# A change to a kernel

A Trainium2 kernel in Tile for eight cores. Each change is traced through the code before it is run; then its result is given, and at the end why.

## The inputs

From the reference program:

~~~python
D_MODEL = 1024
BATCH = 1
SEQ = 256
DEPTH = 2
N_A = DEPTH // 2
N_B = DEPTH - N_A
N_HEADS = 8
HEAD_DIM = D_MODEL // (2 * N_HEADS)
V_DIM = 2 * HEAD_DIM
CONV_WIDTH = 3
N_GROUPS = 4
EXPERTS_PER_GROUP = 4
N_EXPERTS = N_GROUPS * EXPERTS_PER_GROUP
TOP_K = 2
D_EXPERT = D_MODEL // 2
Q_BLOCK = 128
EPS = 1e-6
NEG_INF = -1e30
kernel_name = "yoco_shortconv_diffattn_hmoe_adaln"
_drawn_inputs = setup_float32
def setup_float32(seed: int = 0) -> dict:
    key = jax.random.key(0)
    ks = iter(jax.random.split(key, 40))
    D = D_MODEL
    f32 = jnp.float32
    def nrm(shape, s):
        return jax.random.normal(next(ks), shape, f32) * s
    return {
        "x": nrm((BATCH, SEQ, D), 1.0),
        "c": nrm((BATCH, D), 1.0),
        "mod_w": nrm((DEPTH, D, 6 * D), 0.5 * D ** -0.5),
        "mod_b": nrm((DEPTH, 6 * D), 0.02),
        "norm_mix_g": 1.0 + nrm((DEPTH, D), 0.02),
        "norm_ffn_g": 1.0 + nrm((DEPTH, D), 0.02),
        "conv_in_w": nrm((N_A, D, 3 * D), D ** -0.5),
        "conv_w": nrm((N_A, CONV_WIDTH, D), CONV_WIDTH ** -0.5),
        "conv_b": nrm((N_A, D), 0.02),
        "conv_out_w": nrm((N_A, D, D), D ** -0.5),
        "kv_mod_w": nrm((D, 2 * D), 0.5 * D ** -0.5),
        "kv_mod_b": nrm((2 * D,), 0.02),
        "kv_norm_g": 1.0 + nrm((D,), 0.02),
        "kv_w": nrm((D, 2 * D), D ** -0.5),
        "q_w": nrm((N_B, D, D), D ** -0.5),
        "lam_q1": nrm((N_B, HEAD_DIM), 0.1),
        "lam_k1": nrm((N_B, HEAD_DIM), 0.1),
        "lam_q2": nrm((N_B, HEAD_DIM), 0.1),
        "lam_k2": nrm((N_B, HEAD_DIM), 0.1),
        "subln_g": 1.0 + nrm((N_B, V_DIM), 0.02),
        "o_w": nrm((N_B, D, D), D ** -0.5),
        "router_group_w": nrm((DEPTH, D, N_GROUPS), D ** -0.5),
        "router_group_b": nrm((DEPTH, N_GROUPS), 0.01),
        "router_exp_w": nrm((DEPTH, D, N_EXPERTS), D ** -0.5),
        "router_exp_b": nrm((DEPTH, N_EXPERTS), 0.01),
        "exp_w1": nrm((DEPTH, N_EXPERTS, D, D_EXPERT), D ** -0.5),
        "exp_w3": nrm((DEPTH, N_EXPERTS, D, D_EXPERT), D ** -0.5),
        "exp_w2": nrm((DEPTH, N_EXPERTS, D_EXPERT, D), D_EXPERT ** -0.5),
        "final_norm_g": 1.0 + nrm((D,), 0.02),
    }
def setup_float32(seed=0):
    import zlib
    import numpy as np
    out = dict(_drawn_inputs(seed))
    spreads = {}
    factors = {'norm_mix_g': 3.212,
     'norm_ffn_g': 3.769,
     'conv_b': 6.073,
     'kv_mod_b': 5.704,
     'kv_norm_g': 8.0,
     'lam_q1': 4.506,
     'lam_k1': 5.762,
     'lam_q2': 4.751,
     'lam_k2': 8.0,
     'subln_g': 7.807,
     'router_group_b': 6.49,
     'router_exp_b': 7.587,
     'final_norm_g': 2.743}
    for name, (base, spread) in spreads.items():
        noise = np.random.default_rng([zlib.crc32(name.encode()), seed]).standard_normal(out[name].shape)
        drawn = base * np.exp(spread * noise) if base else spread * noise
        out[name] = __import__('jax').numpy.asarray(drawn.astype(out[name].dtype))
    for name, factor in factors.items():
        out[name] = (out[name] * factor).astype(out[name].dtype)
    return out
def setup_inputs():
    return {k: jnp.asarray(v).astype(jnp.bfloat16) for k, v in setup_float32(0).items()}
~~~

## The kernel

This version passes the check below. Parts that the changes do not touch are left out, as marked.

~~~python
import math
from concourse import mybir
import concourse.bass as bass
ALL = ("core_a", "core_b", "hbm")
G = [list(range(8))]
BF = mybir.dt.bfloat16
F32 = mybir.dt.float32
F16 = mybir.dt.float16
ALU = mybir.AluOpType
AF = mybir.ActivationFunctionType
AX = mybir.AxisListType
EPS = 1e-6
LAMBDA_INIT = 0.8 - 0.6 * math.exp(-0.3)
CAP = 64
LIM = CAP
YS = 16.0
def input_shard_spec():
    return {
        "kv_mod_w": (None, ALL),
        "kv_mod_b": (ALL,),
        "conv_w": (None, None, ALL),
        "conv_b": (None, ALL),
        "conv_out_w": (None, None, ALL),
        "q_w": (None, None, ALL),
        "o_w": (None, None, ALL),
        "router_group_w": (None, ALL, None),
        "router_exp_w": (None, ALL, None),
    }
def kernel(tc, ins, outs):
    nc = tc.nc
    V, S, P, T = nc.vector, nc.scalar, nc.gpsimd, nc.tensor
    import contextlib
    with contextlib.ExitStack() as st:
# ... lines 34 to 37 left out
        def sbt(shape, dt, name, tag=None):
            return sb.tile(shape, dt, name=name, tag=tag or name)
        def p1(shape, dt=F32):
            return ps.tile(shape, dt, name="b1", tag="b1", bufs=8)
        x_sb = wp.tile([128, 2, 1024], BF, name="x_sb")
        c_sb = wp.tile([128, 8], BF, name="c_sb")
        parA = wp.tile([36, 128], BF, name="parA")
        parB = wp.tile([17, 128], BF, name="parB")
        mbr = wp.tile([1, 1792], BF, name="mbr")
        lam4 = wp.tile([4, 64], BF, name="lam4")
        modwa = [wp.tile([128, 8, 256], BF, name=f"modwa{l}", tag="modwa") for l in range(2)]
        modwb = [wp.tile([128, 8, 512], BF, name=f"modwb{l}", tag="modwb") for l in range(2)]
        kvmw = wp.tile([128, 8, 256], BF, name="kvmw")
        ciw = wp.tile([128, 8, 3, 128], BF, name="ciw")
        cow = wp.tile([128, 8, 128], BF, name="cow")
        w1 = [[wp.tile([128, 8, 512], BF, name=f"w1_{l}{e}") for e in range(2)] for l in range(2)]
        w3 = [[wp.tile([128, 8, 512], BF, name=f"w3_{l}{e}") for e in range(2)] for l in range(2)]
        w2 = [[wp.tile([128, 4, 1024], BF, name=f"w2_{l}{e}") for e in range(2)] for l in range(2)]
        qw = wp.tile([128, 8, 128], BF, name="qw")
        kvw = wp.tile([128, 8, 2, 128], BF, name="kvw")
        ow = wp.tile([128, 8, 128], BF, name="ow")
# ... lines 59 to 62 left out
        mhalf = sbt([128, 2], F32, "mhalf")
# ... lines 64 to 66 left out
        pid = nc.partition_id()
        LAG = 2 * 128 * 8 * 512
        bulk = []
        gate = [None]
        def dep(ins_, on):
            tc.add_manual_dep(ins_.ins, on.ins.name, mybir.DependencyInfo(mybir.DependencyClass.Sync, mybir.DependencyReason.DATA), reason="load order")
        def load(out, in_):
            d = nc.sync.dma_start(out=out, in_=in_)
            ahead = 0
            for before, size in reversed(bulk):
                if ahead >= LAG // 2:
                    dep(d, before)
                    break
                ahead += size
            if gate[0] is not None:
                dep(d, gate[0])
                gate[0] = None
            bulk.append((d, out.free_size() * 128))
        def small(out, in_):
            nc.sync.dma_start(out=out, in_=in_)
        def rows(ap):
            return ap.rearrange("(k p) n -> p k n", p=128)
        def expert(n, l, e):
            return ins[n][l, bass.ds(e, 1)].rearrange("o k n -> (o k) n")
        def load_moda(l):
            load(modwa[l][:], ins["mod_w"][l, :, bass.ds(pid * 256, 256)].rearrange("(p k) n -> p k n", p=128))
        def load_modb(l):
            m = ins["mod_w"][l, :, bass.ds(pid * 512 + 2048, 512)].rearrange("(p k) n -> p k n", p=128)
            for h in range(2):
                load(modwb[l][:, h * 4 : (h + 1) * 4, :], m[:, h * 4 : (h + 1) * 4, :])
        def load_ciw(i, k0=0, k1=8):
            load(ciw[:, k0:k1, i, :], rows(ins["conv_in_w"][0, :, bass.ds(pid * 128 + 1024 * i, 128)])[:, k0:k1, :])
        def load_cow(k0, k1):
            load(cow[:, k0:k1, :], rows(ins["conv_out_w"][0])[:, k0:k1, :])
        def load_kv(i):
            load(kvw[:, :, i, :], rows(ins["kv_w"][:, bass.ds(pid * 128 + 1024 * i, 128)]))
        def load_up(l, e, pieces=range(4)):
            for i in pieces:
                t, n, h = ((w1, "exp_w1"), (w3, "exp_w3"))[i // 2] + (i % 2,)
                load(t[l][e][:, h * 4 : (h + 1) * 4, :], rows(expert(n, l, pid * 2 + e))[:, h * 4 : (h + 1) * 4, :])
        def load_up_rows(l, e, i, k0, k1):
            t, n = ((w1, "exp_w1"), (w3, "exp_w3"))[i]
            load(t[l][e][:, k0:k1, :], rows(expert(n, l, pid * 2 + e))[:, k0:k1, :])
        def load_down(l, e, pieces=range(2)):
            for h in pieces:
                load(w2[l][e][:, h * 2 : (h + 1) * 2, :], rows(expert("exp_w2", l, pid * 2 + e))[:, h * 2 : (h + 1) * 2, :])
        def load_down_cols(l, e, c0, c1):
            load(w2[l][e][:, :, c0:c1], rows(expert("exp_w2", l, pid * 2 + e))[:, :, c0:c1])
        def behind(ins_):
            gate[0] = ins_
        load_moda(0)
        load_ciw(1)
        load_ciw(2, 0, 4)
        S.dma_start(out=mbr[:, 0:256], in_=ins["mod_b"][0:1, bass.ds(pid * 256, 256)])
        S.dma_start(out=parA[0:16, :], in_=ins["norm_mix_g"].rearrange("l (j p) -> (l j) p", p=128))
        R_NM, R_CW, R_CB, R_NF = 0, 16, 19, 20
# ... lines 123 to 139 left out
        for l in range(2):
            lall = sbt([128, 9, 62], F32, f"lall{l}")
            V.memset(lall[:, 8, :], 0.0)
            V.memset(lall[:, 8, 20:21], EPS)
            V.memset(lall[:, 8, 41:42], EPS)
            lalls.append(lall)
        salls = []
        for l in range(2):
# ... lines 148 to 150 left out
        id_f = sbt([128, 128], F32, "id_f")
        P.affine_select(out=id_f[:], in_=ones_f[:], pattern=[[-1, 128]], compare_op=ALU.is_equal, fill=0.0, base=0, channel_multiplier=1)
        tri_f = sbt([128, 128], F32, "tri_f")
        P.affine_select(out=tri_f[:], in_=ones_f[:], pattern=[[1, 128]], compare_op=ALU.is_ge, fill=0.0, base=0, channel_multiplier=-1)
# ... lines 155 to 162 left out
        P.dma_start(out=parA[16:19, :], in_=ins["conv_w"][0])
        P.dma_start(out=parA[19:20, :], in_=ins["conv_b"][:, :])
        P.dma_start(out=parA[20:36, :], in_=ins["norm_ffn_g"].rearrange("l (j p) -> (l j) p", p=128))
        rw = wp.tile([128, 2, 20], BF, name="rw")
        rb = wp.tile([128, 2, 20], BF, name="rb")
# ... lines 168 to 172 left out
        V.tensor_copy(tri_b[:], tri_f[:])
        iota_b = sbt([128, CAP], BF, "iota_b")
        V.tensor_copy(iota_b[:], iota_i[:])
        xsq = sbt([128, 2, 1024], BF, "xsq", tag="g1")
        xss = sbt([128, 2], F32, "xss")
        ct = sbt([128, 8], F32, "ct")
        S.activation(ct[:], c_sb[:], AF.Tanh, scale=0.5)
        S.activation(xsq[:, 0, :], x_sb[:, 0, :], AF.Square, accum_out=xss[:, 0:1])
        S.dma_start(out=mbr[:, 256:768], in_=ins["mod_b"][0:1, bass.ds(pid * 512 + 2048, 512)])
        ct2 = sbt([128, 8], F32, "ct2")
        V.tensor_scalar(ct2[:], ct[:], 0.5, 0.5, op0=ALU.mult, op1=ALU.add)
        cf = sbt([128, 8], F32, "cf")
        V.tensor_mul(cf[:], ct2[:], c_sb[:])
# ... lines 186 to 189 left out
        def gemv(out, parts):
            tiles = [(w, b0, j) for w, b0, n in parts for j in range(n)]
            for i, (w, b0, j) in enumerate(tiles):
                T.matmul(out[:, i, :], mbr[:, b0 + j * 128 : b0 + (j + 1) * 128], one2[:], start=i == 0, stop=False)
            for h in range(2):
                for i, (w, b0, j) in enumerate(tiles):
                    for k in range(4 * h, 4 * h + 4):
                        T.matmul(out[:, i, :], w[:, k, j * 128 : (j + 1) * 128], cact[:, k, :], start=False, stop=k == 7 and i == len(tiles) - 1)
        def gather(pairs, inside=None):
            with tc.collective(replica_groups=G, shared_outs=[o for o, _ in pairs], sems=len(pairs)) as cc:
                if inside:
                    inside()
                for (o, i), sem in zip(pairs, cc.sems):
                    inc = cc.remote_dma_broadcast_einops(o, i, remote_sem=sem, repeat="R p f -> S p R f")
                    assert inc == 16
                for (o, i), sem in zip(pairs, cc.sems):
                    cc.wait_inc(sem, 16, acquire=[o])
        def warm(n):
            if not n:
                return
            wt = p1([128, 128])
            for _ in range(n):
                T.matmul(wt[:], ones_b[:], ones_b[:], start=True, stop=True)
        warm(34)
        xms = sbt([128, 2], F32, "xms")
        V.tensor_scalar(xms[:], xss[:], 1.0 / 1024, EPS, op0=ALU.mult, op1=ALU.add)
        xr = sbt([128, 2], F32, "xr")
        mp0 = p1([128, 2, 2])
        gemv(mp0, [(modwa[0], 0, 2)])
        warm(5)
        xo = sbt([128, 2, 128], BF, "xo")
        V.tensor_copy(xo[:], x_sb[:, :, bass.ds(pid * 128, 128)])
        m0s = sbt([128, 2], F32, "m0s")
        i_m0 = V.tensor_reduce(m0s[:], mp0[:], axis=AX.X, op=ALU.add)
        m0 = sbt([128, 8, 2], F32, "m0")
        gather([(m0[:], m0s[:])], lambda: P.tensor_tensor(xr[:], xms[:], mhalf[:], op=ALU.pow))
        behind(i_m0)
        load_ciw(2, 4, 8)
# ... lines 228 to 239 left out
        for q in range(4):
            for k in range(2):
                for t in range(2):
                    T.matmul(xtp[q][:, k, t * 128 : (t + 1) * 128], x_sb[:, t, (2 * q + k) * 128 : (2 * q + k + 1) * 128], xd[:, t, :], start=True, stop=True)
            (S.copy if q % 2 else V.tensor_copy)(xnT[:, 2 * q : 2 * q + 2, :], xtp[q][:])
        pt = p1([128, 36], BF)
        T.transpose(pt[:], parA[:], id_b[0:36, 0:36])
# ... lines 247 to 252 left out
        a0 = sbt([128, 8], F32, "a0")
        V.scalar_tensor_tensor(a0[:], m0f[:, 1, :], 1.0, fm[:, R_NM : R_NM + 8], op0=ALU.add, op1=ALU.mult)
        b0 = m0f[:, 0, :]
        warm(9)
        h0 = sbt([128, 8, 256], F16, "h0", tag="g3")
        for k in range(8):
            if k in (2, 6):
                S.activation(h0[:, k, :], xnT[:, k, :], AF.Identity, bias=b0[:, k : k + 1], scale=a0[:, k : k + 1])
            else:
                (P if k in (3, 7) else V).tensor_scalar(h0[:, k, :], xnT[:, k, :], a0[:, k : k + 1], b0[:, k : k + 1], op0=ALU.mult, op1=ALU.add)
        cwd = sbt([128, 3, 128], F16, "cwd")
        for w in range(3):
# ... lines 265 to 268 left out
        def late_params_a():
# ... lines 270 to 274 left out
            V.tensor_copy(fmB[:], ptb[:])
            V.tensor_copy(gown[:, 2:3], fmB[:, bass.ds(pid + 9, 1)])
            gsub = sbt([128, 1], F32, "gsub")
            V.tensor_scalar(gsub[:], fmB[:, 8:9], 1.0 - LAMBDA_INIT, None, op0=ALU.mult)
# ... lines 279 to 283 left out
        def late_params_b():
            lsp = p1([128, 2])
            T.matmul(lsp[:], ones_f[0:64, :], L1["lt"][:], start=True, stop=True)
            le = sbt([128, 2], F32, "le")
            S.activation(le[:], lsp[:], AF.Exp)
            neglam = sbt([128, 1], F32, "neglam")
            V.scalar_tensor_tensor(neglam[:], le[:, 1:2], -LAMBDA_INIT, le[:, 0:1], op0=ALU.add, op1=ALU.subtract)
            L1.update(neglam=neglam)
        up = [p1([128, 256]) for _ in range(3)]
# ... lines 293 to 296 left out
        cg = sbt([128, 256], F32, "cg")
        S.activation(cg[:], up[1][:], AF.Copy, scale=1.0 / YS)
        V.tensor_mul(z[:, 2:258], up[2][:], cg[:])
        bg = sbt([128, 256], F32, "bg", tag="zc")
# ... lines 301 to 304 left out
        yc = sbt([128, 256], F16, "yc")
        i_yc = V.scalar_tensor_tensor(yc[:], fir[:], cbs[:], bg[:], op0=ALU.add, op1=ALU.mult)
        mp0b = p1([128, 4, 2])
        gemv(mp0b, [(modwb[0], 256, 4)])
        m0b = sbt([128, 4], F32, "m0b")
        V.tensor_reduce(m0b[:], mp0b[:], axis=AX.X, op=ALU.add)
        ya = sbt([128, 8, 256], F16, "ya", tag="g4")
        m0ball = sbt([128, 8, 4], F32, "m0ball")
# ... lines 313 to 317 left out
        load_up_rows(0, 0, 0, 6, 8)
        warm(40)
        e16s = sbt([16, 8], BF, "e16s")
        V.tensor_add(e16s[:], id_b[0:16, 0:8], id_b[0:16, 8:16])
        e16 = sbt([16, 8, 128], BF, "e16")
        V.tensor_copy(e16[:], e16s[:].unsqueeze(2).broadcast_to([16, 8, 128]))
        slope = sbt([128, 1], F32, "slope")
        V.tensor_copy(slope[:], slopes[:, bass.ds(pid, 1)])
        alibi, dfs = [], []
        for qt in range(2):
# ... lines 328 to 332 left out
        for i, r in enumerate((R_NF, R_NF + 8)):
            V.tensor_copy(gown[:, i : i + 1], fm[:, bass.ds(pid + r, 1)])
        xT = sbt([128, 256], F32, "xT0", tag="x3T")
        V.tensor_copy(xT[:], xop[:])
# ... lines 337 to 341 left out
        def own_columns(l, mb):
            own = sbt([128, 4], F32, f"own{l}")
            mc = sbt([128, 4, 8], F32, f"mc{l}")
            V.tensor_copy(mc[:].rearrange("p v k -> p (v k)").rearrange("p (r j) -> p r j", j=4), mb)
            V.tensor_copy(own[:], mc[:, :, bass.ds(pid, 1)].rearrange("p v o -> p (v o)"))
            L1[f"mc{l}"] = mc
            return own
        def ffn_params(l, own):
            arow = sbt([128, 1], F32, f"arow{l}")
            V.scalar_tensor_tensor(arow[:], own[:, 2:3], 1.0, gown[:, l : l + 1], op0=ALU.add, op1=ALU.mult)
            rws = sbt([128, 20], F32, f"rws{l}")
            V.tensor_scalar(rws[:], rw[:, l, :], arow[:], None, op0=ALU.mult)
            return arow, rws
        def ffn_shift(l, own):
            mc = L1[f"mc{l}"]
            def early():
                rf = rfs[l]
                cp = p1([128, 20])
                T.matmul(cp[:], own[:, 1:2].broadcast_to([128, 128]), rf[:], start=True, stop=True)
                lsb = sbt([128, 62], F32, f"lsb{l}")
                V.tensor_copy(lsb[:, 42:62], cp[:])
                return lsb
            def late(evac):
                bhl = sbt([128, 2, 8], BF, f"bhl{l}")
                V.tensor_copy(bhl[:, 0, :], mc[:, 1, :])
                V.tensor_sub(bhl[:, 1, :], mc[:, 1, :], bhl[:, 0, :])
                bp = p1([16, 128], BF)
                T.transpose(bp[:], bhl[:].rearrange("p a k -> p (a k)"), id_b[:])
                bT = sbt([16, 128], BF, f"bT{l}")
                evac()
                V.tensor_copy(bT[:], bp[:])
                return bT
            return early, late
        def project(allx, w):
            pp = p1([128, 256])
            for k in range(8):
                T.matmul(pp[:], w[:, k, :], allx[:, k, 0:256], start=k == 0, stop=k == 7)
            return pp
        def residual(pp, gate_ap, xold, name):
            xnew = sbt([128, 256], F32, name)
            V.scalar_tensor_tensor(xnew[:], pp[:], gate_ap, xold[:], op0=ALU.mult, op1=ALU.add)
            return xnew
        def overflow(l, xT, own, xall, pos, rstd, cwb):
            wu = w1[l][0], w3[l][0]
            wd = w2[l][0]
# ... lines 387 to 403 left out
            with tc.For_i(0, 16, 1) as e:
                for t_, n in ((wu[0], "exp_w1"), (wu[1], "exp_w3")):
                    nc.sync.dma_start(out=t_[:], in_=rows(expert(n, l, e)))
                nc.sync.dma_start(out=wd[:, :, 0:128], in_=rows(expert("exp_w2", l, e)[:, bass.ds(pid * 128, 128)]))
                V.tensor_scalar(pr[:], pos[:, :, bass.ds(e, 1)].rearrange("p t o -> p (t o)"), float(-LIM), None, op0=ALU.add)
                V.tensor_mul(cwe[:], cwb[:, :, bass.ds(e, 1)].rearrange("p t o -> p (t o)"), rstd[:])
                with tc.For_i(0, (256 - LIM + CAP - 1) // CAP, 1):
                    for t in range(2):
                        V.tensor_scalar(so[:, t, :], iota_b[:], pr[:, t : t + 1], rstd[:, t : t + 1], op0=ALU.is_equal, op1=ALU.mult)
                        V.tensor_scalar(sx[:, t, :], iota_b[:], pr[:, t : t + 1], cwe[:, t : t + 1], op0=ALU.is_equal, op1=ALU.mult)
                    V.tensor_scalar(pr[:], pr[:], float(-CAP), None, op0=ALU.add)
                    for q in range(2):
                        tkp = pb[q][0:CAP, :].rearrange("p (k f) -> p k f", k=4)
# ... lines 417 to 419 left out
                    for k in range(8):
                        T.transpose(hpo[:, k, :], tok[:, k, :], id_h[0:CAP, 0:CAP])
                    V.tensor_tensor(ho[:], hpo, shift, op=ALU.add)
                    hpair = []
                    for i, w in enumerate(wu):
# ... lines 425 to 427 left out
                        hpair.append(h_)
                    S.activation(tho[:], hpair[0], AF.Tanh, scale=0.5)
                    V.scalar_tensor_tensor(go[:], tho[:], 1.0, hpair[0], op0=ALU.add, op1=ALU.mult)
                    V.tensor_mul(hido[:], go[:], hpair[1])
                    for j in range(4):
                        T.transpose(htp[:, j, :], hido[:, j * 128 : (j + 1) * 128], id_b[0:CAP, 0:CAP])
                    V.tensor_copy(hidt[:], htp)
                    yo_ = pb[3][0:CAP, 0:128]
                    for j in range(4):
                        T.matmul(yo_, hidt[:, j, :], wd[:, j, 0:128], start=j == 0, stop=j == 3)
                    V.tensor_copy(yo[:], yo_)
                    for t in range(2):
                        T.transpose(tpo[:, t * 128 : (t + 1) * 128], sx[:, t, :], id_b[:])
                    V.tensor_copy(sco[:], tpo)
                    opo = pb[2][:, 0:256]
                    T.matmul(opo, yo[:], sco[:], start=True, stop=True)
                    V.scalar_tensor_tensor(xT[:], opo, own[:, 3:4], xT[:], op0=ALU.mult, op1=ALU.add)
        def moe(l, xT, fp, x_loads, y_loads, pool_loads, after_a2a, ride=None, after_combine=lambda: None):
            own, arow, rws, shift_early, shift_late = fp
            sq = sbt([128, 256], BF, f"sq{l}", tag="m_sq")
            S.activation(sq[:], xT[:], AF.Square, scale=1.0 / 32)
            xa = sbt([128, 256], BF, f"xa{l}", tag="m_xa")
            V.tensor_scalar(xa[:], xT[:], arow[:], None, op0=ALU.mult)
            lsb = shift_early()
            lp = p1([128, 42])
            T.matmul(lp[:, 0:20], xT[:, 0:128], rws[:], start=True, stop=True)
            T.matmul(lp[:, 21:41], xT[:, 128:256], rws[:], start=True, stop=True)
            for t in range(2):
                T.matmul(lp[:, t * 21 + 20 : t * 21 + 21], sq[:, t * 128 : (t + 1) * 128], ones_b[:, 0:1], start=True, stop=True)
            xp = p1([128, 256], BF)
            for t in range(2):
                T.transpose(xp[:, t * 128 : (t + 1) * 128], xa[:, t * 128 : (t + 1) * 128], id_b[:])
            bT = shift_late(lambda: V.tensor_copy(lsb[:, 0:42], lp[:]))
            xb = sbt([128, 256], BF, f"xb{l}", tag="m_xb")
            i_xb = S.copy(xb[:], xp[:])
            lall = lalls[l]
            V.tensor_copy(lall[:, 8, 42:62], rb[:, l, :])
            xall = sbt([128, 8, 256], BF, f"xall{l}", tag="g1")
            gather([(lall[:, 0:8, :], lsb[:]), (xall[:], xb[:])])
            behind(i_xb)
            x_loads()
            hp = [p1([128, 2, 128]) for _ in range(4)]
            for k in range(8):
                T.matmul(hp[k // 2][:, k % 2, :], bT[:], e16[:, k, :], start=k % 2 == 0, stop=False)
            warm(24)
            lg = sbt([128, 62], F32, f"lg{l}", tag="m_lg")
            V.tensor_reduce(lg[:], lall[:].rearrange("p r f -> p f r"), axis=AX.X, op=ALU.add)
            lv = lg[:, 0:42].rearrange("p (t f) -> p t f", t=2)
            rstd = sbt([128, 2], F32, f"rstd{l}", tag="m_rstd")
            P.tensor_tensor(rstd[:], lv[:, :, 20:21].rearrange("p t o -> p (t o)"), mhalf[:], op=ALU.pow)
            lo = sbt([128, 2, 20], F32, f"lo{l}", tag="m_lo")
            for t in range(2):
                V.scalar_tensor_tensor(lo[:, t, :], lv[:, t, 0:20], rstd[:, t : t + 1], lg[:, 42:62], op0=ALU.mult, op1=ALU.add)
            gmax = sbt([128, 2], F32, f"gmax{l}", tag="m_gmax")
            V.tensor_reduce(gmax[:], lo[:, :, 0:4], axis=AX.X, op=ALU.max)
            pen = sbt([128, 2, 4], F32, f"pen{l}", tag="m_pen")
            V.tensor_tensor(pen[:], lo[:, :, 0:4], gmax[:].unsqueeze(2).broadcast_to([128, 2, 4]), op=ALU.is_lt)
            em = sbt([128, 2, 16], F32, f"em{l}", tag="m_em")
            for t in range(2):
                V.scalar_tensor_tensor(
                    em[:, t, :].rearrange("p (g e) -> p g e", g=4),
                    pen[:, t, :].unsqueeze(2).broadcast_to([128, 4, 4]),
                    -1e30,
                    lo[:, t, 4:20].rearrange("p (g e) -> p g e", g=4),
                    op0=ALU.mult,
                    op1=ALU.add,
                )
            top = sbt([128, 2, 8], F32, f"top{l}", tag="m_top")
            for t in range(2):
                V.max(out=top[:, t, :], in_=em[:, t, :])
            mask = sbt([128, 2, 16], BF, f"mask{l}", tag="m_mask")
            V.tensor_tensor(mask[:], em[:], top[:, :, 1:2].broadcast_to([128, 2, 16]), op=ALU.is_ge)
            rk = p1([128, 2, 16])
            T.matmul(rk[:, 0, :], tri_b[:], mask[:, 0, :], start=True, stop=True)
            T.matmul(rk[:, 1, :], ones_b[:], mask[:, 0, :], start=True, stop=False)
            T.matmul(rk[:, 1, :], tri_b[:], mask[:, 1, :], start=False, stop=True)
            warm(11)
            pos = sbt([128, 2, 16], F32, f"pos{l}", tag="m_pos")
            V.tensor_mul(pos[:], rk[:], mask[:])
            most = sbt([128, 1], mybir.dt.int32, f"most{l}")
            sel = sbt([128, 2, 2, CAP], F16, f"sel{l}", tag="m_sel")
            pown = sbt([128, 2, 2], F32, f"pown{l}", tag="m_pown")
            V.tensor_copy(pown[:], pos[:, :, bass.ds(pid * 2, 2)])
            for t in range(2):
                for e in range(2):
                    V.tensor_scalar(sel[:, t, e, :], iota_b[:], pown[:, t, e : e + 1], rstd[:, t : t + 1], op0=ALU.is_equal, op1=ALU.mult)
            gd = sbt([128, 2, 4], F32, f"gd{l}", tag="m_gd")
            V.tensor_reduce(most[:], rk[:, 1, :], axis=AX.X, op=ALU.max)
            ed = sbt([128, 2, 16], F32, f"ed{l}", tag="m_ed")
            dd = sbt([128, 2], F32, f"dd{l}", tag="m_dd")
            P.tensor_tensor(dd[:], top[:, :, 1:2].rearrange("p t o -> p (t o)"), top[:, :, 0:1].rearrange("p t o -> p (t o)"), op=ALU.subtract)
            for t in range(2):
                P.tensor_scalar(gd[:, t, :], lo[:, t, 0:4], gmax[:, t : t + 1], None, op0=ALU.subtract)
            for t in range(2):
                P.tensor_scalar(ed[:, t, :], em[:, t, :], top[:, t, 0:1], None, op0=ALU.subtract)
            de = sbt([128, 2], F32, f"de{l}", tag="m_de")
            S.activation(de[:], dd[:], AF.Exp)
            ge = sbt([128, 2, 4], F32, f"ge{l}", tag="m_ge")
            dg = sbt([128, 2], F32, f"dg{l}", tag="m_dg")
            for t in range(2):
                S.activation(ge[:, t, :], gd[:, t, :], AF.Exp, accum_out=dg[:, t : t + 1])
            ee = sbt([128, 2, 16], F32, f"ee{l}", tag="m_ee")
            S.activation(ee[:], ed[:], AF.Exp)
            P.tensor_scalar(de[:], de[:], 2.0, 2.0, op0=ALU.mult, op1=ALU.add)
            P.tensor_mul(dg[:], dg[:], rstd[:])
            P.tensor_mul(dg[:], dg[:], de[:])
            rd = sbt([128, 2], F32, f"rd{l}", tag="m_rd")
            P.tensor_tensor(rd[:], dg[:], mone[:], op=ALU.pow)
            em2 = sbt([128, 2, 16], F32, f"em2{l}", tag="m_em2")
            P.tensor_mul(em2[:], ee[:], mask[:])
            cwb = sbt([128, 2, 16], BF, f"cwb{l}", tag="m_cwb")
            P.tensor_mul(cwb[:], em2[:], rd[:].unsqueeze(2).broadcast_to([128, 2, 16]))
            pool_loads()
            hg = sbt([128, 8, 128], BF, f"hg{l}", tag="m_hg")
            selv = sel[:].rearrange("p t e c -> p t (e c)")
            for k in range(8):
                for t in range(2):
                    T.matmul(hp[k // 2][:, k % 2, :], xall[:, k, t * 128 : (t + 1) * 128], selv[:, t, :], start=False, stop=t == 1 and k % 2 == 1)
            for i in range(4):
                (V.tensor_copy if i % 2 else S.copy)(hg[:, 2 * i : 2 * i + 2, :], hp[i][:])
            sw = sbt([128, 2, 16, CAP], BF, f"sw{l}", tag="g3")
            def build_sw(t):
                V.tensor_tensor(
                    sw[:, t],
                    iota_b[:].unsqueeze(1).broadcast_to([128, 16, CAP]),
                    pos[:, t, :].unsqueeze(2).broadcast_to([128, 16, CAP]),
                    op=ALU.is_equal,
                )
            sc = sbt([128, 8, 256], BF, f"sc{l}", tag="g4")
            ys = sbt([128, 8, 128], BF, f"ys{l}", tag="m_ys")
            hids = {}
            hh = {}
            def up_mm(e, w):
                h_ = p1([128, 4, CAP])
                for k0 in (0, 4):
                    for j in range(4):
                        for k in range(k0, k0 + 4):
                            T.matmul(h_[:, j, :], w[:, k, j * 128 : (j + 1) * 128], hg[:, k, e * CAP : (e + 1) * CAP], start=k == 0 and j == 0, stop=k == 7 and j == 3)
                return h_
            def hidden(e):
                th = sbt([128, 4, CAP], F32, f"th{l}{e}", tag="m_th")
                S.activation(th[:], hh[e, 0][:], AF.Tanh, scale=0.5)
                gg = sbt([128, 4, CAP], F32, f"gg{l}{e}", tag="m_gg")
                V.scalar_tensor_tensor(gg[:], th[:], 1.0, hh[e, 0][:], op0=ALU.add, op1=ALU.mult)
                hid = sbt([128, 4, CAP], BF, f"hid{l}{e}", tag=f"m_hid{e}")
                V.tensor_mul(hid[:], gg[:], hh[e, 1][:])
                hids[e] = hid
            def combine_matrices():
                for h in range(4):
                    tp = p1([128, 2, 256], BF)
                    for r in range(2):
                        for t in range(2):
                            e = 2 * (h * 2 + r)
                            T.transpose(tp[:, r, t * 128 : (t + 1) * 128], sw[:, t, e : e + 2, :].rearrange("p e c -> p (e c)"), id_b[:])
                    (V.tensor_copy if h % 2 else S.copy)(sc[:, h * 2 : (h + 1) * 2, :], tp[:])
            def combine_weights():
                cwo = sbt([128, 2, 2], BF, f"cwo{l}", tag="m_cwo")
                V.tensor_copy(cwo[:], cwb[:, :, bass.ds(pid * 2, 2)])
                wsp = p1([128, 1])
                for e in range(2):
                    for t in range(2):
                        T.matmul(wsp[e * CAP : (e + 1) * CAP, :], sel[:, t, e, :], cwo[:, t, e : e + 1], start=t == 0, stop=t == 1)
                V.tensor_copy(ws[:], wsp[:])
            ws = sbt([128, 1], F32, f"ws{l}", tag="m_ws")
            yp = []
            def down_mm(e, n):
                for j in range(4):
                    T.matmul(yp[n][e * CAP : (e + 1) * CAP, :], hids[e][:, j, :], w2[l][e][:, j, n * 256 : (n + 1) * 256], start=j == 0, stop=j == 3)
            def down0():
                yp.extend(p1([128, 256]) for _ in range(4))
                for n in range(4):
                    down_mm(0, n)
            def scale_y(eng, n, c0, c1):
                dst = ys[:, 2 * n : 2 * n + 2, :].rearrange("p r f -> p (r f)")[:, c0:c1]
                if eng is V:
                    return V.tensor_scalar(dst, yp[n][:, c0:c1], ws[:], None, op0=ALU.mult)
                return S.activation(dst, yp[n][:, c0:c1], AF.Copy, scale=ws[:])
            def check_overflow():
                n_most = nc.values_load(most[127:128, 0:1], min_val=0, max_val=256)
                with tc.If(n_most > LIM):
                    overflow(l, xT, own, xall, pos, rstd, cwb)
            hh[0, 0] = up_mm(0, w1[l][0])
            build_sw(0)
            hh[0, 1] = up_mm(0, w3[l][0])
            hidden(0)
            if l == 0:
                build_sw(1)
                down0()
                combine_matrices()
                hh[1, 0] = up_mm(1, w1[l][1])
                combine_weights()
                hh[1, 1] = up_mm(1, w3[l][1])
                hidden(1)
            else:
                hh[1, 0] = up_mm(1, w1[l][1])
                build_sw(1)
                hh[1, 1] = up_mm(1, w3[l][1])
                hidden(1)
                combine_weights()
                combine_matrices()
                down0()
            if l == 0:
                check_overflow()
            for n in range(4):
                down_mm(1, n)
                if n < 3:
                    scale_y(V if n % 2 else S, n, 0, 256)
            scale_y(S, 3, 0, 128)
            i_ys = scale_y(V, 3, 128, 256)
            yr = sbt([128, 8, 128], BF, f"yr{l}", tag="m_yr")
            ride_out = ride[0] if ride else []
            with tc.collective(replica_groups=G, shared_outs=[yr[:]] + ride_out, sems=1 + len(ride_out)) as cc:
                inc = cc.remote_dma_broadcast_einops(yr[:], ys[:], remote_sem=cc.sems[0], rearrange="R P S F -> S P R F")
                behind(i_ys)
                y_loads()
                if ride:
                    cc.remote_dma_broadcast_einops(ride_out[0], ride[1](), remote_sem=cc.sems[1], repeat="R p f -> S p R f")
                cc.wait_inc(cc.sems[0], inc, acquire=[yr[:]])
                if ride:
                    cc.wait_inc(cc.sems[1], 16, acquire=ride_out)
            if l == 1:
                check_overflow()
            after_a2a()
            op_ = p1([128, 256])
            for r in range(8):
                T.matmul(op_[:], yr[:, r, :], sc[:, r, :], start=r == 0, stop=r == 7)
            after_combine()
            xnew = sbt([128, 256], F32, f"xmoe{l}", tag="m_xmoe")
            V.scalar_tensor_tensor(xnew[:], op_[:], own[:, 3:4], xT[:], op0=ALU.mult, op1=ALU.add)
            return xnew
        rfs = []
        for l in range(2):
            rf = sbt([128, 20], F32, f"rwF{l}")
            V.tensor_copy(rf[:], rw[:, l, :])
            rfs.append(rf)
        def ffn_inputs(l, mb, allx, w, gscale, xold, name):
            own = own_columns(l, mb)
            pp = project(allx, w)
            g = own[:, 0:1]
            if gscale != 1.0:
                gs = sbt([128, 1], F32, f"gs{l}")
                V.tensor_scalar(gs[:], g, gscale, None, op0=ALU.mult)
                g = gs[:]
            arow, rws = ffn_params(l, own)
            shift_early, shift_late = ffn_shift(l, own)
            return residual(pp, g, xold, name), (own, arow, rws, shift_early, shift_late)
# ... lines 674 to 679 left out
        def layer1_gemv(i):
            mp1[i] = p1([128, 2, 2])
            gemv(mp1[i], [((modwa[1], 768, 2), (kvmw, 1536, 2))[i]])
        def layer1_sum(out, i):
            V.tensor_reduce(out, mp1[i][:], axis=AX.X, op=ALU.add)
        def ride0():
            warm(10)
            layer1_gemv(0)
            layer1_sum(m1s[:], 0)
            warm(6)
            return m1s[:]
        def after_combine0():
            warm(6)
            layer1_gemv(1)
            warm(5)
        def loads_x1():
            load_up(0, 0, [2, 3])
            load_down(0, 0)
            load_up(0, 1)
            load_down_cols(0, 1, 0, 512)
            load_down_cols(0, 1, 512, 768)
            load_down_cols(0, 1, 768, 1024)
            load_moda(1)
            load_kvmw(0, 4)
        def load_kvmw(k0, k1):
            load(kvmw[:, k0:k1, :], ins["kv_mod_w"].rearrange("(p k) n -> p k n", p=128)[:, k0:k1, :])
        def loads_y1():
            load_kvmw(4, 8)
            load(qw[:], rows(ins["q_w"][0]))
        def pool_loads0():
            P.dma_start(out=parB[0:8, :], in_=ins["kv_norm_g"].rearrange("(j p) -> j p", p=128))
            P.dma_start(out=parB[8:9, :], in_=ins["subln_g"][:, :])
            P.dma_start(out=parB[9:17, :], in_=ins["final_norm_g"].rearrange("(j p) -> j p", p=128))
            for i, n in enumerate(("lam_q1", "lam_q2", "lam_k1", "lam_k2")):
                P.dma_start(out=lam4[i : i + 1, :], in_=ins[n][:, :])
            P.dma_start(out=mbr[:, 768:1024], in_=ins["mod_b"][1:2, bass.ds(pid * 256, 256)])
            P.dma_start(out=mbr[:, 1024:1536], in_=ins["mod_b"][1:2, bass.ds(pid * 512 + 2048, 512)])
            P.dma_start(out=mbr[:, 1536:1792], in_=ins["kv_mod_b"].rearrange("(o n) -> o n", o=1))
        def after_y0():
            late_params_a()
        xT = moe(0, xT, fp0, loads_x1, loads_y1, pool_loads0, after_y0, ([m1[:]], ride0), after_combine0)
        def ssq_partial(xT, tag, s_):
            sq = sbt([128, 256], BF, f"sq{tag}", tag="m_sq")
            S.activation(sq[:], xT[:], AF.Square, scale=1.0 / 32)
            sp = p1([128, 2])
            for t in range(2):
                T.matmul(sp[:, t : t + 1], sq[:, t * 128 : (t + 1) * 128], ones_b[:, 0:1], start=True, stop=True)
            return V.tensor_copy(s_[:, 0:2], sp[:])
        def rstd_of(sall, tag):
            s_ = sbt([128, 2], F32, f"ssum{tag}")
            V.tensor_reduce(s_[:], sall[:, :, 0:2].rearrange("p r f -> p f r"), axis=AX.X, op=ALU.add)
            r_ = sbt([128, 2], F32, f"rstd{tag}")
            P.tensor_tensor(r_[:], s_[:], mhalf[:], op=ALU.pow)
            return r_
        V.tensor_copy(x2b[:], xT[:])
# ... lines 735 to 746 left out
        aq = sbt([128, 8], F32, "aq")
        V.scalar_tensor_tensor(aq[:], m1c[:, 1, :], 1.0, fm[:, R_NM + 8 : R_NM + 16], op0=ALU.add, op1=ALU.mult)
        qws = sbt([128, 8, 128], BF, "qws")
        kvws = sbt([128, 8, 2, 128], BF, "kvws", tag="g5")
        def scale_v(out, w, a, k):
            V.tensor_scalar(out, w, a[:, k : k + 1], None, op0=ALU.mult)
        def scale_s(out, w, a, k):
            S.activation(out, w, AF.Copy, scale=a[:, k : k + 1])
        warm(26)
        for k in range(8):
            (scale_s if k in (2, 5, 7) else scale_v)(qws[:, k, :], qw[:, k, :], aq, k)
        sh = sbt([128, 2, 8], BF, "sh")
        V.tensor_copy(sh[:, 0, :], m1c[:, 0, :])
        rs2 = rstd_of(salls[0], "a")
        V.tensor_copy(m1c[:, 2:4, :].rearrange("p v k -> p (v k)").rearrange("p (r j) -> p r j", j=2), salls[0][:, 0:8, 2:4])
        akv = sbt([128, 8], F32, "akv")
        V.scalar_tensor_tensor(akv[:], m1c[:, 3, :], 1.0, L1["fmB"][:, 0:8], op0=ALU.add, op1=ALU.mult)
        V.tensor_copy(sh[:, 1, :], m1c[:, 2, :])
        rs2h = sbt([128, 2], F16, "rs2h")
# ... lines 766 to 773 left out
        for k in range(8):
            T.matmul(bp[:], qw[:, k, :], sh[:, 0, k : k + 1], start=k == 0, stop=k == 7)
        warm(8)
        bq = sbt([128, 1], F32, "bq")
        V.tensor_scalar(bq[:], bp[:], 0.125, None, op0=ALU.mult)
# ... lines 779 to 782 left out
        qT = sbt([128, 256], BF, "qT")
        S.activation(qT[:], q0[:], AF.Identity, bias=bq[:], scale=0.125)
        def scale_p(out, w, a, k):
            P.tensor_scalar(out, w, a[:, k : k + 1], None, op0=ALU.mult)
        for k in range(8):
            (scale_p if k == 4 else scale_s if k > 5 else scale_v)(kvws[:, k, 0, :], kvw[:, k, 0, :], akv, k)
        sp = {}
        for qt in (1, 0):
# ... lines 791 to 806 left out
        for k in range(8):
            (scale_p if k < 3 else scale_s if k < 6 else scale_v)(kvws[:, k, 1, :], kvw[:, k, 1, :], akv, k)
        for qt in (1, 0):
            n = 128 * (qt + 1)
# ... lines 811 to 813 left out
        for t in range(2):
            for k in range(8):
                T.matmul(vp[:, t, :], x2all[:, k, t * 128 : (t + 1) * 128], kvws[:, k, 1, :], start=k == 0, stop=k == 7)
        warm(16)
        nm, ex, sm, rc, rd_ = {}, {}, {}, {}, {}
        for qt in (1, 0):
# ... lines 820 to 825 left out
            for i in range(2):
                V.tensor_reduce(nm[qt][:, i : i + 1], sp[qt, i][:], axis=AX.X, op=ALU.max, negate=True)
                S.activation(ex[qt][:, i, :], sp[qt, i][:], AF.Exp, bias=nm[qt][:, i : i + 1], accum_out=sm[qt][:, i : i + 1])
        vv = sbt([128, 2, 128], BF, "vv")
        for t in range(2):
            V.scalar_tensor_tensor(vv[:, t, :], vp[:, t, :], rs2[:, t : t + 1], bv[:], op0=ALU.mult, op1=ALU.add)
        aT = {}
        for qt in (1, 0):
# ... lines 834 to 841 left out
            at = sbt([128, n], F16, f"at{qt}")
            (V.tensor_copy if qt == 0 else S.copy)(at[:], tp[:])
            aT[qt] = at
            warm((0, 4)[qt])
        ovp = [p1([128, 129]) for _ in range(2)]
        oss = sbt([128, 2], F32, "oss")
# ... lines 848 to 850 left out
        for qt in (1, 0):
            for b in range(qt + 1):
                T.matmul(ovp[qt][:, 0:128], aT[qt][:, b * 128 : (b + 1) * 128], vv[:, b, :], start=b == 0, stop=b == qt)
            S.activation(osq[:, qt, :], ovp[qt][:], AF.Square, scale=128.0 ** -0.5, accum_out=oss[:, qt : qt + 1])
        mp1b = p1([128, 4, 2])
        gemv(mp1b, [(modwb[1], 1024, 4)])
        warm(8)
        orr = sbt([128, 2], F32, "orr")
        P.tensor_tensor(orr[:], oss[:], mhalf[:], op=ALU.pow)
        on = sbt([128, 2, 128], BF, "on")
        V.tensor_scalar(on[:, 0, :], ovp[0][:, 0:128], orr[:, 0:1], None, op0=ALU.mult)
        S.activation(on[:, 1, :], ovp[1][:, 0:128], AF.Copy, scale=orr[:, 1:2])
        otp = p1([128, 256], BF)
        for t in range(2):
            T.transpose(otp[:, t * 128 : (t + 1) * 128], on[:, t, :], id_b[:])
        oT = sbt([128, 256], BF, "oT")
        i_o = V.tensor_scalar(oT[:], otp[:], L1["gsub"][:], None, op0=ALU.mult)
        m1bs = sbt([128, 4], F32, "m1bs")
        V.tensor_reduce(m1bs[:], mp1b[:], axis=AX.X, op=ALU.add)
        oall = sbt([128, 8, 256], BF, "oall", tag="g2")
        m1b = sbt([128, 8, 4], F32, "m1b")
        gather([(oall[:], oT[:]), (m1b[:], m1bs[:])])
        behind(i_o)
        warm(36)
        load_up(1, 0, [3])
        load_up(1, 1, [0])
        xT, fp1 = ffn_inputs(1, m1b[:], oall, ow, 1.0, xT, "x3T")
        def loads_x3():
            load_down(1, 0)
            load_up(1, 1, [1, 2, 3])
            load_down_cols(1, 1, 0, 512)
            load_down_cols(1, 1, 512, 1024)
        xT = moe(1, xT, fp1, loads_x3, lambda: None, lambda: None, lambda: warm(19))
        xg = sbt([128, 256], BF, "xg")
        V.tensor_scalar(xg[:], xT[:], gown[:, 2:3], None, op0=ALU.mult)
        xgp = p1([128, 256], BF)
        for t in range(2):
            T.transpose(xgp[:, t * 128 : (t + 1) * 128], xg[:, t * 128 : (t + 1) * 128], id_b[:])
        xgb = sbt([128, 256], BF, "xgb")
        V.tensor_copy(xgb[:], xgp[:])
        ss4 = sbt([128, 2], F32, "ss4")
        ssq_partial(xT, "f", ss4)
        x4all = sbt([128, 8, 256], BF, "x4all", tag="g1")
        gather([(salls[1][:, 0:8, :], ss4[:]), (x4all[:], xgb[:])])
        rs4 = rstd_of(salls[1], "f")
        x4v = x4all[:].rearrange("p r (t f) -> p t r f", t=2)
        res = sbt([128, 2, 8, 128], BF, "res", tag="g2")
        for t in range(2):
            V.tensor_scalar(res[:, t], x4v[:, t], rs4[:, t : t + 1], None, op0=ALU.mult)
            (nc.sync if t else nc.scalar).dma_start(out=outs[0][0, t * 128 : (t + 1) * 128, :], in_=res[:, t].rearrange("p r f -> p (r f)"))
~~~

## The check

Each version is built for the chip and then run in the instruction-level simulator with its race detector on. The run must end, and the outputs must be finite and agree with the reference within bounds. A version can fail by a data race, a semaphore race, a deadlock, NaN or inf, wrong values, a read of memory that it has not written, or a refusal by the build. The simulator fills memory that was never written with NaN and refuses most reads of bytes that still belong to an earlier tile. Tile gives a tile its slot at its first write; tiles of one tag take their slots in the order in which the code first writes them, while other ready work may be reordered; a deadlock over slots is found when the kernel is built.

## Change 1, to the kernel above

~~~diff
--- before.py
+++ after.py
@@ -469,12 +469,15 @@
             hp = [p1([128, 2, 128]) for _ in range(4)]
             for k in range(8):
                 T.matmul(hp[k // 2][:, k % 2, :], bT[:], e16[:, k, :], start=k % 2 == 0, stop=False)
-            warm(24)
+            warm((50, 55)[l])
             lg = sbt([128, 62], F32, f"lg{l}", tag="m_lg")
+            lv = lg[:, 0:42].rearrange("p (t f) -> p t f", t=2)
+            ms = sbt([128, 2], F32, f"ms{l}")
+            for t in range(2):
+                V.tensor_reduce(ms[:, t : t + 1], lall[:, :, 21 * t + 20 : 21 * t + 21].rearrange("p r f -> p f r"), axis=AX.X, op=ALU.add)
+            rstd = sbt([128, 2], F32, f"rstd{l}", tag="m_rstd")
+            P.tensor_tensor(rstd[:], ms[:], mhalf[:], op=ALU.pow)
             V.tensor_reduce(lg[:], lall[:].rearrange("p r f -> p f r"), axis=AX.X, op=ALU.add)
-            lv = lg[:, 0:42].rearrange("p (t f) -> p t f", t=2)
-            rstd = sbt([128, 2], F32, f"rstd{l}", tag="m_rstd")
-            P.tensor_tensor(rstd[:], lv[:, :, 20:21].rearrange("p t o -> p (t o)"), mhalf[:], op=ALU.pow)
             lo = sbt([128, 2, 20], F32, f"lo{l}", tag="m_lo")
             for t in range(2):
                 V.scalar_tensor_tensor(lo[:, t, :], lv[:, t, 0:20], rstd[:, t : t + 1], lg[:, 42:62], op0=ALU.mult, op1=ALU.add)
@@ -501,16 +504,14 @@
             T.matmul(rk[:, 0, :], tri_b[:], mask[:, 0, :], start=True, stop=True)
             T.matmul(rk[:, 1, :], ones_b[:], mask[:, 0, :], start=True, stop=False)
             T.matmul(rk[:, 1, :], tri_b[:], mask[:, 1, :], start=False, stop=True)
-            warm(11)
+            warm(16)
             pos = sbt([128, 2, 16], F32, f"pos{l}", tag="m_pos")
             V.tensor_mul(pos[:], rk[:], mask[:])
             most = sbt([128, 1], mybir.dt.int32, f"most{l}")
             sel = sbt([128, 2, 2, CAP], F16, f"sel{l}", tag="m_sel")
-            pown = sbt([128, 2, 2], F32, f"pown{l}", tag="m_pown")
-            V.tensor_copy(pown[:], pos[:, :, bass.ds(pid * 2, 2)])
             for t in range(2):
                 for e in range(2):
-                    V.tensor_scalar(sel[:, t, e, :], iota_b[:], pown[:, t, e : e + 1], rstd[:, t : t + 1], op0=ALU.is_equal, op1=ALU.mult)
+                    (P if t + e == 2 else V).tensor_scalar(sel[:, t, e, :], iota_b[:], pos[:, t, bass.ds(pid * 2 + e, 1)], rstd[:, t : t + 1], op0=ALU.is_equal, op1=ALU.mult)
             gd = sbt([128, 2, 4], F32, f"gd{l}", tag="m_gd")
             V.tensor_reduce(most[:], rk[:, 1, :], axis=AX.X, op=ALU.max)
             ed = sbt([128, 2, 16], F32, f"ed{l}", tag="m_ed")
@@ -540,14 +541,14 @@
             pool_loads()
             hg = sbt([128, 8, 128], BF, f"hg{l}", tag="m_hg")
             selv = sel[:].rearrange("p t e c -> p t (e c)")
-            for k in range(8):
-                for t in range(2):
+            for t in range(2):
+                for k in range(8):
                     T.matmul(hp[k // 2][:, k % 2, :], xall[:, k, t * 128 : (t + 1) * 128], selv[:, t, :], start=False, stop=t == 1 and k % 2 == 1)
             for i in range(4):
                 (V.tensor_copy if i % 2 else S.copy)(hg[:, 2 * i : 2 * i + 2, :], hp[i][:])
             sw = sbt([128, 2, 16, CAP], BF, f"sw{l}", tag="g3")
             def build_sw(t):
-                V.tensor_tensor(
+                (P if l == 1 and t == 1 else V).tensor_tensor(
                     sw[:, t],
                     iota_b[:].unsqueeze(1).broadcast_to([128, 16, CAP]),
                     pos[:, t, :].unsqueeze(2).broadcast_to([128, 16, CAP]),
@@ -619,16 +620,18 @@
                 hh[1, 1] = up_mm(1, w3[l][1])
                 hidden(1)
             else:
+                build_sw(1)
                 hh[1, 0] = up_mm(1, w1[l][1])
-                build_sw(1)
                 hh[1, 1] = up_mm(1, w3[l][1])
                 hidden(1)
                 combine_weights()
                 combine_matrices()
-                down0()
+                yp.extend(p1([128, 256]) for _ in range(4))
             if l == 0:
                 check_overflow()
             for n in range(4):
+                if l == 1:
+                    down_mm(0, n)
                 down_mm(1, n)
                 if n < 3:
                     scale_y(V if n % 2 else S, n, 0, 256)
@@ -896,5 +899,12 @@
         x4v = x4all[:].rearrange("p r (t f) -> p t r f", t=2)
         res = sbt([128, 2, 8, 128], BF, "res", tag="g2")
         for t in range(2):
-            V.tensor_scalar(res[:, t], x4v[:, t], rs4[:, t : t + 1], None, op0=ALU.mult)
-            (nc.sync if t else nc.scalar).dma_start(out=outs[0][0, t * 128 : (t + 1) * 128, :], in_=res[:, t].rearrange("p r f -> p (r f)"))
+            for h in range(2):
+                rr = slice(4 * h, 4 * h + 4)
+                if t == 1 and h == 0:
+                    S.activation(res[:, t, rr], x4v[:, t, rr], AF.Copy, scale=rs4[:, t : t + 1])
+                else:
+                    V.tensor_scalar(res[:, t, rr], x4v[:, t, rr], rs4[:, t : t + 1], None, op0=ALU.mult)
+                (nc.scalar if t == 1 and h == 0 else nc.sync).dma_start(
+                    out=outs[0][0, t * 128 : (t + 1) * 128, h * 512 : (h + 1) * 512], in_=res[:, t, rr].rearrange("p r f -> p (r f)")
+                )
~~~

### Trace

1. Inventory of the diff, in order.
 - Routing head: `warm(24)` becomes 50/55. A new tile `ms{l}` is [128,2] F32. `rstd` now comes from `ms`, and the `lg` reduction follows it.
 - Selection: `warm(11)` becomes 16. `pown` (tag `m_pown`) is removed. The scalar operand becomes `pos[:, t, bass.ds(pid * 2 + e, 1)]`, and the (t,e)=(1,1) case moves to GpSimd.
 - Dispatch matmuls into the four `hp` banks: the loops are swapped to t outer, k inner.
 - `build_sw(1)` goes to GpSimd at l=1 and is issued before `up_mm(1, w1)`. `sw` has tag `g3`.
 - l=1 down projection: `down0()` becomes a bare `yp.extend`, and `down_mm(0, n)` moves into the final loop.
 - Output: each `res[:, t]` is split into two halves of four r-blocks. One half is computed on ScalarE, and there are four DMAs of 512 columns.

2. Are the `ms` bytes the same numbers that `lg` gave? For t=0 the slice is column 20, and for t=1 it is column 41. The old `lv[:, t, 20]` is `lg` column 21t+20, so columns 20 and 41 again. The input after `"p r f -> p f r"` is [128,1,9] and the output `ms[:, t : t + 1]` is [128,1], so axis X sums nine entries. Row 8 holds EPS there, from `V.memset(lall[:, 8, 20:21], EPS)` and its twin at 41. Both columns of `ms` are written before `P.tensor_tensor(rstd[:], ms[:], mhalf[:], op=ALU.pow)`. All operands are F32 [128,2] in SBUF, so GpSimd may read them. The sum is the same.

3. Is `lv` used before `lg` is written? `lv` is only a view. Its first reader is now the `lo` loop with `lv[:, t, 0:20]`, which follows `V.tensor_reduce(lg[:], ...)`. The old reader, the pow, now reads `ms`. The arrival wait on `lall` stays with the `cc.wait_inc(sem, 16, acquire=[o])` in `gather`, which precedes both reductions. Space: `ms` has one name per layer, two small tiles, against one removed `m_pown`. Growth is a few tens of bytes per partition.

4. Do the longer `warm` calls take more PSUM? Each call makes one `p1([128, 128])`, 512 bytes in one bank, and repeats `start=True, stop=True` into it. At `warm((50, 55)[l])` four `hp` tiles are open, so five of eight banks of tag `b1` are in use. The later `rk` and its `warm(16)` tile bring it to seven even if the first warm tile has not been released. The count of matmuls changes time only.

5. Selection: who wrote the scalar? `V.tensor_mul(pos[:], rk[:], mask[:])` fills all of `pos` first. For core 0, e=0 and 1 give columns 0 and 1; for core 3, 6 and 7; for core 7, 14 and 15, the last of 16. The old copy took `bass.ds(pid * 2, 2)` and then column e, so the values match. The operand is [128,1] F32 and `rstd[:, t : t + 1]` is F32 too, which meets the Trainium skill's rule that two pointer scalars in one VectorE instruction share a dtype. All operands start at partition 0, so no quadrant mismatch arises.

6. Is a pointer scalar with a register-held offset accepted? The kernel's other run-time slices appear as a main tensor input, for example `V.tensor_copy(slope[:], slopes[:, bass.ds(pid, 1)])`, or in a DMA. No printed line uses one as the scalar of `tensor_scalar`. The Trainium skill describes pointer scalars as [P,1] operands and does not say that their address must be static, nor that it may be in a register. This stays open as a builder risk, without a line that turns it into a failure.

7. Is the GpSimd selection legal? `P if t + e == 2` holds only for t=1, e=1. `iota_b`, `pos`, `rstd` and `sel` are all SBUF; `rk` in PSUM is not touched. GpSimd already runs a two-pointer `tensor_scalar` with F16 output for `h0[:, k, :]` at k=3 and 7. It needs `pos` from VectorE and `rstd` from its own earlier pow; Tile makes the waits, and each Q7 core reads only its own partitions. The regions `sel[:, t, e, :]` are disjoint between the two engines.

8. `hp` accumulation, by hand. The bias matmuls run first: k=0 with `start=True` clears bank 0's bits and writes half 0, and k=1 with `start=False` overwrites clear bits in half 1. Then t=0 runs k=0..7 over banks 0,0,1,1,2,2,3,3, all adding; t=1 repeats it and stops at k=1,3,5,7. No start occurs in this sweep, so no bits are cleared between passes. k=1,t=1 is the last write of bank 0, after k=0,t=1. `hg` copies read `hp[i]` after all writers. Each sum has the same three terms.

9. `build_sw(1)` on GpSimd: inputs are `iota_b` BF and `pos` F32, both broadcast views in SBUF, and the output is `sw[:, 1]` in BF. A broadcast three-dimensional view already goes to GpSimd in `P.tensor_mul(cwb[:], em2[:], rd[:].unsqueeze(2)...)`. Small integers 0..63 in BF are exact, so `is_equal` is unaffected. The neighbours on that queue are `cwb` before it and the combining collective after it. Its reader is `combine_matrices()`, later in the same branch. Could it close a cycle? It needs only `pos`, `iota_b` and the `g3` slot already claimed by `build_sw(0)`, none of which depends on later PE work.

10. Bank slots at l=1. First writes run `hh[0,0]`, `hh[0,1]`, `hh[1,0]`, `hh[1,1]`, `wsp`, four `tp`, then `yp[0]`..`yp[3]`. The extend makes no write, so slots come at `down_mm(0, n)`. Trip n=0: e=0 writes partitions 0–63, e=1 writes 64–127, then ScalarE scales. Trip n=1 opens `yp[1]` and VectorE scales. Trip n=3 fills `yp[3]`, then both engines read its halves: `scale_y(S, 3, 0, 128)` and `scale_y(V, 3, 128, 256)`, unchanged code that Tile's same-bank tracking serialises.

11. Does one expert's `start=j == 0` wipe the other's sums? The Trainium skill says the clear covers the bank in the quadrants written; 0–63 and 64–127 are different quadrants. `hids[0]` and `hids[1]` have separate tags and stay live. For l=0 `down0()` remains, so every `yp` half is written once. `ws` is written by `combine_weights()` before the loop in both branches. The loop is sound.

12. Output: `rr` is 0:4, then 4:8. `x4v[:, t, rr]` is [128,4,128], equal to `res[:, t, rr]`. Flattened, that is 512 columns, going to `h * 512`. The four (t,h) rectangles are disjoint and cover 256 by 1024. `AF.Copy` with a [128,1] scale is already used in `scale_s`. Each DMA reads only the half its producer wrote.

13. `pown` has no remaining printed reader; `overflow` is partly left out, but its printed signature takes `pos`, not `pown`.

14. Weighing: no race, stale read, cycle or changed value was found. The riskiest new access is the register-offset scalar `pos[:, t, bass.ds(pid * 2 + e, 1)]` on VectorE and GpSimd. Its bytes are closed by `V.tensor_mul(pos[:], rk[:], mask[:])`; only its acceptance by the build is unproved. The forecast is a pass, with a build refusal as the main alternative.

Verdict before the run: it passes the check (chance of passing: 79 in 100).

### Result

The version was refused by the build.

~~~text
AssertionError: tensor_tensor on nc.gpsimd: is_equal with in0 dt.bfloat16, in1 dt.float32 and out dt.bfloat16 has no Pool-engine datapath: with a floating-point out the Pool engine runs only pow, or add, subtract and mult on floating-point inputs (neuron-cc: NCC_IBIR766 "the Pool engine only supports pow/add/subtract/mult for float TensorTensor", or NCC_IXCG966 / NCC_IXCG083 when in0 is a 32- or 64-bit integer); use nc.vector.tensor_tensor
~~~

## Trying a fix

The message refuses a two-tensor `is_equal` on GpSimd with inputs bfloat16 and float32 and output bfloat16. Those are `iota_b`, `pos` and `sw[:, t]` in `build_sw`, which the change sends to `P` when `l == 1 and t == 1`. Trace step 9 checked memory, broadcasting and the exactness of the integers, but took `P.tensor_mul(cwb[:], ...)` as precedent: a multiply is on the message's list, a comparison is not. A change of dtype to float32 would not help, since any floating-point output allows only pow, add, subtract and mult. The comparison must run on VectorE, as it does for the other three calls. The printed two-tensor GpSimd calls elsewhere use only pow, subtract or mult. The GpSimd `is_equal` building `sel` is a `tensor_scalar`, traced in layer 0 before this call, so it was not what the build refused.

~~~diff
--- before.py
+++ after.py
@@ -549,5 +549,5 @@
             sw = sbt([128, 2, 16, CAP], BF, f"sw{l}", tag="g3")
             def build_sw(t):
-                (P if l == 1 and t == 1 else V).tensor_tensor(
+                V.tensor_tensor(
                     sw[:, t],
                     iota_b[:].unsqueeze(1).broadcast_to([128, 16, CAP]),
~~~

All four `build_sw` calls then take the engine that already built this comparison in the passing kernel. The earlier place of `build_sw(1)` stays; it needs only `pos`, `iota_b` and the `g3` slot already held, so no cycle arises. No tile or byte is added. What remains is a later refusal hidden by this one, likeliest in the GpSimd `sel` operation or its register-held scalar, or a fault in the reordered down projection. A pass is likely. Chance of passing: 85 in 100.

The patched version passed the check.

The pass confirms that the engine choice in `build_sw` was the refused line and that the build accepts the rest; the patched version was not run on a chip. The patch cures the fault for the check and gives up `build_sw(1)` on GpSimd at l=1. "The comparison must run on VectorE" is too strong: sixteen GpSimd `tensor_scalar` comparisons, one per expert as in `sel`, are an untried alternative.

## Why change 1 failed

The rule comes from the build's message: the opcode, the instruction kind and the dtypes together decide whether GpSimd can run an operation, and here a comparison of two tensors with a floating-point output cannot. Layouts, slots and values play no part. Before the change the same call stood on `V.tensor_tensor`, which protected it.

On a chip. The build refuses this version, so no program exists and nothing reaches a chip.

The trace in hindsight. Nobody asked in step 9 whether the opcode exists for that instruction on GpSimd. The printed code held a clue: the comparisons `pen`, `mask` and `build_sw` all stood on `V`. That pattern raises the question; the rule itself appears only in the message.

Step 6 put the build risk on the register-offset scalar `pos[:, t, bass.ds(pid * 2 + e, 1)]`, and step 14 repeated it as the riskiest access. The patched version keeps that line and passes, so the build accepts it on both engines. Step 7's GpSimd `tensor_scalar` comparison is likewise kept, though its precedent `h0` used mult and add and did not show `is_equal` legal.

Step 9 also gives the BF values as 0..63, which no printed line shows: the lines that fill `iota_i` are left out, and `tri_f` keeps its diagonal, so a selected token's rank in `pos` starts at 1. Values up to 64 are exact in BF as well, so nothing turned on it.

To carry over. When a change moves an elementwise instruction from VectorE to GpSimd, check the opcode together with the instruction kind and dtypes: a Pool `tensor_tensor` with floating-point output takes only pow, or add, subtract and mult on floating-point inputs. An existing Pool call with another opcode, or a `tensor_scalar` with the same one, is no precedent.
